# A change to a kernel

A Trainium2 kernel in Tile. Each change is traced through the code before it is run; then its result is given, and at the end why.

## The inputs

From the reference program:

~~~python
D_MODEL = 2048
BATCH = 1
SEQ = 128
DEPTH = 2
DEC_BATCH = 1
DEC_SEQ = 128
PAST_LEN = 128
GRID_W = 64
N_MIXERS = 2
N_HYENA = (DEPTH + 1) // 2
N_RET = DEPTH // 2
D_FF = 4 * D_MODEL
EPS = 1e-6
HYENA_ORDER = 2
FILTER_BANDS = 16
FILTER_EMB = 1 + 2 * FILTER_BANDS
FILTER_WIDTH = 64
DECAY_FAST_PCT = 0.3
DECAY_SLOW_PCT = 1.5
DECAY_TARGET = 1e-2
MIN_DECAY = math.log(DECAY_TARGET) / DECAY_SLOW_PCT
MAX_DECAY = math.log(DECAY_TARGET) / DECAY_FAST_PCT
RET_HEADS = 8
RET_DK = D_MODEL // RET_HEADS
RET_DV = 2 * D_MODEL // RET_HEADS
RET_CHUNK = 128
ROPE_BASE = 10000.0
kernel_name = "hyena_retnet_prefix_dit_step"
~~~

The reference program's inputs, by name, type and shape:

~~~text
x_prompt: float32 [1, 128, 2048]
x_sample: float32 [1, 128, 2048]
state_ret: float32 [1, 1, 2, 8, 256, 512]
c: float32 [1, 2048]
c_ctx: float32 [2048]
w_ada: float32 [2, 2048, 12288]
b_ada: float32 [2, 12288]
norm_g: float32 [2, 2, 2048]
final_g: float32 [2048]
hy_w_in: float32 [1, 2048, 6144]
hy_b_in: float32 [1, 6144]
hy_conv_w: float32 [1, 3, 6144]
hy_conv_b: float32 [1, 6144]
hy_f_w1: float32 [1, 33, 64]
hy_f_b1: float32 [1, 64]
hy_f_w2: float32 [1, 64, 64]
hy_f_b2: float32 [1, 64]
hy_f_w3: float32 [1, 64, 64]
hy_f_b3: float32 [1, 64]
hy_f_freq: float32 [1, 3, 64]
hy_f_wout: float32 [1, 64, 8192]
hy_f_skip: float32 [1, 2, 2048]
hy_w_out: float32 [1, 2048, 2048]
hy_b_out: float32 [1, 2048]
ret_w_qkvg: float32 [1, 2048, 12288]
ret_decay: float32 [1, 2, 8]
ret_gn_g: float32 [1, 4096]
ret_w_o: float32 [1, 4096, 2048]
mlp_w1: float32 [2, 2048, 8192]
mlp_w2: float32 [2, 8192, 2048]
~~~

## The kernel

This version passes the check below. Parts that the changes do not touch are left out, as marked.

~~~python
import math
from collections import deque
from contextlib import ExitStack
import numpy as np
import concourse.bass as bass
import concourse.tile as tile
from concourse import mybir
from concourse._compat import with_exitstack
F32 = mybir.dt.float32
F32R = mybir.dt.float32r
AF = mybir.ActivationFunctionType
ALU = mybir.AluOpType
PSUM = bass.MemoryType.PSUM
P = 128
D = 2048
KT = 16
EPS = 1e-6
# ... lines 18 to 23 stand in the diff
_n = 0
for _name, _cnt in (("b_in", 48), ("taps", 144), ("conv_b", 48), ("b_out", 16), ("norm_g", 64),
                    ("final_g", 16), ("gn_g", 32), ("b_ada", 192), ("c", 32), ("decay", 16)):
    _COLS[_name] = (_n, _cnt)
    _n += _cnt
NCOL = _n
_HC = {"ident": 0, "ones": 128, "C": 256, "nS": 384, "C1": 512, "S": 640, "Ci": 768, "nSi": 896}
NHC = 1024
_RC = {"cos": 0, "sin": 128, "q0": 256, "q1": 384, "kcol": 512, "dpos": 514, "dneg": 642, "mlow": 770, "mup": 898}
# ... lines 33 to 36 left out
    def tile(self, *a, **k):
        return self.pool.tile(*a, **k)
@with_exitstack
def hybrid_trunk_kernel(ctx: ExitStack, tc, a):
    nc = tc.nc
    V, S, T, G = nc.vector, nc.scalar, nc.tensor, nc.gpsimd
    ctx.enter_context(tc.manual_schedule())
    per = ctx.enter_context(tc.tile_pool(name="per", bufs=1))
    rawp = ctx.enter_context(tc.tile_pool(name="raw", bufs=NRAW))
    splp = ctx.enter_context(tc.tile_pool(name="spl", bufs=LOOK + 1))
    hp = ctx.enter_context(tc.tile_pool(name="hp", bufs=8))
    nrm = ctx.enter_context(tc.tile_pool(name="nrm", bufs=1))
    adap = ctx.enter_context(tc.tile_pool(name="adap", bufs=1))
    pacc = ctx.enter_context(tc.tile_pool(name="pacc", bufs=3, space=PSUM))
    pside = ctx.enter_context(tc.tile_pool(name="pside", bufs=5, space=PSUM))
    cols = per.tile([P, NCOL], F32, name="cols")
    S.dma_start(out=cols, in_=a["cols"])
# ... lines 54 to 58 left out
    def hcm(name):
        o = _HC[name]
        return hc[0][:, o:o + 128] if o < 256 else hc[1][:, o - 256:o - 128]
    def x_of(j):
        return xT[j // 2][:, j % 2, :]
    eps = per.tile([P, 1], F32, name="eps")
    V.memset(eps, EPS)
# ... lines 66 to 71 left out
    for r in range(2):
        V.memset(sel[:, r, r:r + 1], 1.0)
    modT = [per.tile([P, 6, KT, 2], F32, name=f"mod{l}") for l in range(2)]
    Amod = [per.tile([P, 2, KT, 2], F32, name=f"amod{l}") for l in range(2)]
# ... lines 76 to 81 stand in the diff
    ready = deque()
    ada_state = {}
# ... lines 84 to 89 stand in the diff
                seen.add(k)
                loads.append((k, a[k[0]][k[1:]] if u[0] == "w" else a["w_ada"][k]))
    def dma_more():
        while stream["dma"] < len(loads) and stream["live"] < NRAW:
            k, src = loads[stream["dma"]]
            t = rawp.tile([P, 2048], F32, tag="raw", name="raw")
            nc.sync.dma_start(out=t, in_=src)
            raws[k] = t
            stream["dma"] += 1
            stream["live"] += 1
    def used(k):
        uses[k] -= 1
        if uses[k] == 0:
            del raws[k]
            stream["live"] -= 1
            dma_more()
    def ada_finish(l, v, half, ps):
        ks = slice(8 * half, 8 * half + 8)
        tr = nrm.tile([P, 8, 32], F32, tag="adatr", name="adatr")
        V.transpose(out=tr.rearrange("p k m -> p (k m)"), in_=ps)
        V.tensor_tensor(
            out=modT[l][:, v, ks], in0=tr[:, :, 0:2],
            in1=col("b_ada", l * 96 + v * 16 + 8 * half, 8).unsqueeze(2).broadcast_to([P, 8, 2]), op=ALU.add)
        if v in (1, 4):
            h = v // 4
            V.scalar_tensor_tensor(
                out=Amod[l][:, h, ks], in0=modT[l][:, v, ks], scalar=1.0,
# ... lines 117 to 129 stand in the diff
        return st_
    def ada_mm(st_, lhsT, rhs, last):
        if "ps" not in st_:
            st_["ps"] = pside.tile([P, 256], F32, tag="s", name="ada_ps")
        for c in range(4):
            T.matmul(st_["ps"][32 * c:32 * c + 32, :], lhsT, rhs[:, 256 * c:256 * c + 256],
                     start=not st_["started"], stop=last, tile_position=(0, 32 * c))
        st_["started"] = True
    def ada_done(u, st_):
        if st_["left"]:
# ... lines 140 to 146 stand in the diff
        for r in range(2):
            ada_mm(st_, sel[:, r, :], st_["acc"][:, r], r == 1)
        ada_finish(*u[1:4], st_["ps"])
    def ada_pe(u):
        st_ = ada_state_of(u)
        w = raws[u[1:5]].rearrange("p (k c) -> p k c", k=2)
        for k in range(2):
            ada_mm(st_, cpad[:, 2 * u[4] + k, :], w[:, k], k == 1 and st_["left"] == 0 and "acc" not in st_)
        used(u[1:5])
        ada_done(u, st_)
    def ada_dve(u):
        st_ = ada_state_of(u)
        _, l, v, half, i, k, r = u
        w = raws[u[1:5]].rearrange("p (k c) -> p k c", k=2)
        kt = 2 * i + k
        if "acc" not in st_:
            while sums:
                sums.popleft()()
            st_["acc"] = adap.tile([P, 2, 1024], F32, tag="adaacc", name="adaacc")
        acc = st_["acc"][:, r]
        sc = cact[:, kt, r:r + 1]
        if r in st_:
            V.scalar_tensor_tensor(out=acc, in0=w[:, k], scalar=sc, in1=acc, op0=ALU.mult, op1=ALU.add)
        else:
            V.tensor_scalar(out=acc, in0=w[:, k], scalar1=sc, scalar2=None, op0=ALU.mult)
            st_[r] = True
        used(u[1:5])
        ada_done(u, st_)
    def consume():
# ... lines 176 to 181 stand in the diff
            ada_pe(u)
            return True
        if u[0] == "ad":
            ada_dve(u)
            return True
        src = raws[u[1]][:, 1024 * u[2]:1024 * u[2] + 1024]
        wh = splp.tile([P, 8, 128], F32R, tag="wh", name="wh")
        wl = splp.tile([P, 8, 128], F32R, tag="wl", name="wl")
        whf = wh.rearrange("p k c -> p (k c)")
        S.copy(whf, src)
        V.tensor_tensor(out=wl.rearrange("p k c -> p (k c)"), in0=src, in1=whf.bitcast(F32), op=ALU.subtract)
# ... lines 193 to 201 stand in the diff
            n -= 1
# ... lines 203 to 218 stand in the diff
                + [(t, h) for t in range(lead, n) for h in range(n_half)])
    def products(acc, w, x, first, last):
        wh, wl = w
        T.matmul(acc, wh, x[:, 0:256], start=first, stop=False)
        T.matmul(acc, wh, x[:, 256:512], start=False, stop=False)
        T.matmul(acc, wl, x[:, 0:256], start=False, stop=last)
    def gemm(act, n_half, evacs, mid=None, quarter=None):
        accs = {}
        todo = order(len(evacs), n_half)
        def next_w():
            while not ready:
                consume()
            return ready.popleft()[1:]
        def step(t, hf):
            if hf == 0:
                accs[t] = pacc.tile([P, 256], F32, tag="acc", name="acc")
            wh, wl = next_w()
            for k in range(8):
                products(accs[t], (wh[:, k, :], wl[:, k, :]), act(hf * 8 + k),
                         hf == 0 and k == 0, hf == n_half - 1 and k == 7)
            top_up()
# ... lines 240 to 246 stand in the diff
            for t, _ in group:
                accs[t] = pacc.tile([P, 256], F32, tag="acc", name="acc")
                ws_.append(next_w())
            for k in range(8):
                if k == 4 and quarter is not None:
                    quarter()
                for (t, _), (wh, wl) in zip(group, ws_):
                    products(accs[t], (wh[:, k, :], wl[:, k, :]), act(k), k == 0, False)
# ... lines 255 to 260 stand in the diff
                n -= 1
                if n == 0:
                    break
    sq_acc = [None]
    def warm(func):
        t = nrm.tile([P, 1], F32, tag="warm", name="warm")
        S.activation(out=t, in_=eps, func=func)
    def residual(l, vec, j, acc, last):
        x = x_of(j)
        for r in range(2):
            V.scalar_tensor_tensor(out=x[:, r * 128:(r + 1) * 128], in0=acc[:, r * 128:(r + 1) * 128],
                                   scalar=modT[l][:, vec, j, r:r + 1], in1=x[:, r * 128:(r + 1) * 128],
                                   op0=ALU.mult, op1=ALU.add)
        if last:
            square(j)
    def square(j):
        if j == 0:
            sq_acc[0] = nrm.tile([P, 256], F32, tag="sqacc", name="sqacc")
            S.activation(out=sq_acc[0], in_=x_of(0), func=AF.Square)
            return
        sq = nrm.tile([P, 256], F32, tag="sq", name="sq")
        S.activation(out=sq, in_=x_of(j), func=AF.Square)
        if j < 15:
            V.tensor_tensor(out=sq_acc[0], in0=sq_acc[0], in1=sq, op=ALU.add)
        else:
            sq_acc.append(sq)
    def rstd_a():
        ps = pside.tile([P, 2], F32, tag="s", name="ms_ps")
        sqs = [sq_acc[0], sq_acc.pop()]
        for r in range(2):
            for i, sq in enumerate(sqs):
                T.matmul(ps[:, r:r + 1], sq[:, r * 128:(r + 1) * 128], hcm("ones")[:, 0:1],
                         start=(i == 0), stop=(i == 1))
        rt = nrm.tile([P, 2], F32, tag="rt", name="rt")
        S.activation(out=rt, in_=ps, func=AF.Sqrt, bias=eps)
        V.reciprocal(rt, rt)
        dg = nrm.tile([P, 2, 128], F32, tag="dg", name="dg")
        for r in range(2):
            V.tensor_scalar(out=dg[:, r], in0=hcm("ident"), scalar1=rt[:, r:r + 1], scalar2=float(D),
                            op0=ALU.mult, op1=ALU.mult)
        return dg
    def rstd_b(dg):
        rp = pside.tile([P, 256], F32, tag="s", name="rstd_ps")
        T.matmul(rp, hcm("ones"), dg.rearrange("p r t -> p (r t)"), start=True, stop=True)
        return rp
# ... lines 306 to 312 stand in the diff
            norm_tiles(l, h, rstd, pool, range(4, 8), tiles, lambda i: top_up(1))
        return (lambda k: tiles[k // 2][:, k % 2, :]), mid
    def norm_tiles(l, h, rstd, nt, idx, tiles, between=None):
        def stage_a(i):
            both = nt.tile([P, 2, 2, 256], F32, tag="u", name="nt")
            t, h32 = both[:, 0], both[:, 1]
            V.tensor_tensor(out=t, in0=xT[i], in1=rstd.unsqueeze(1).broadcast_to([P, 2, 256]), op=ALU.mult)
# ... lines 320 to 343 left out
    def split_to(dst, src):
        S.copy(dst[:, 0:256], src)
        return lambda: V.tensor_tensor(out=dst[:, 256:512], in0=src, in1=dst[:, 0:256].bitcast(F32), op=ALU.subtract)
# ... lines 347 to 349 left out
    def ws(name, idx, n, n_half):
        return [("w",) + idx(t, h) for t, h in order(n, n_half)]
    def full(name, *lead):
        return lambda t, h: ((name,) + lead + (t,), h)
    def weave(main, extra, head=0, tail=0):
        n, m = len(main) - head - tail, len(extra)
        out, j = main[:head], 0
        for i in range(n):
            out.append(main[head + i])
            while j < m and (j + 1) * n <= (i + 1) * m:
# ... lines 360 to 374 stand in the diff
        for q in range(4):
            out += ws("w1", lambda t, h: (("w1", l, 16 * q + t), h), 16, 2)
            out += ws("w2", lambda t, h: (("w2", l, q, t), h), 16, 2)
        return out
    def wo_plan(g):
# ... lines 380 to 386 stand in the diff
    first = ws("hy_w_in", lambda t, h: (("hy_w_in", hy_in[t]), h), 48, 2)
# ... lines 388 to 396 stand in the diff
    def log_decays(pool):
        e = [pool.tile([P, 16], F32, name=f"lge{i}") for i in range(4)]
        dec = col("decay", 0, 16)
        S.activation(out=e[0], in_=dec, func=AF.Abs)
        S.activation(out=e[0], in_=e[0], func=AF.Exp, scale=-1.0)
        V.tensor_scalar(out=e[1], in0=e[0], scalar1=2.0, scalar2=None, op0=ALU.add)
        V.reciprocal(e[1], e[1])
        V.tensor_tensor(out=e[1], in0=e[1], in1=e[0], op=ALU.mult)
        V.tensor_tensor(out=e[2], in0=e[1], in1=e[1], op=ALU.mult)
        V.memset(e[3], 1.0 / 19.0)
        for m in range(8, -1, -1):
            V.tensor_tensor(out=e[3], in0=e[3], in1=e[2], op=ALU.mult)
            V.tensor_scalar(out=e[3], in0=e[3], scalar1=1.0 / (2 * m + 1), scalar2=None, op0=ALU.add)
        V.tensor_tensor(out=e[3], in0=e[3], in1=e[1], op=ALU.mult)
        V.tensor_scalar(out=e[0], in0=dec, scalar1=0.0, scalar2=None, op0=ALU.min)
        V.scalar_tensor_tensor(out=lg, in0=e[3], scalar=-2.0, in1=e[0], op0=ALU.mult, op1=ALU.add)
        for d in range(2):
            S.activation(out=kdec[:, 8 * d:8 * d + 8], in_=lg[:, 8 * d:8 * d + 8], func=AF.Exp,
                         scale=kcol[:, d:d + 1])
    with ExitStack() as hy:
        up = hy.enter_context(tc.tile_pool(name="hy_u", bufs=8))
# ... lines 418 to 421 left out
        fl = fls.enter_context(tc.tile_pool(name="flt", bufs=1))
        fs = fl.tile([P, 326], F32, name="fs")
        S.dma_start(out=fs[0:64, :], in_=a["fsmall"][:, 0:326])
        win = fl.tile([P, D], F32, name="win")
        h3 = fl.tile([P, 128], F32, name="h3")
        S.dma_start(out=h3[64:65, :], in_=a["fsmall"][0:1, 326:454])
        S.dma_start(out=hc[0], in_=a["hc"][:, 0:256])
# ... lines 429 to 433 left out
        S.activation(out=cact.rearrange("p k r -> p (k r)"), in_=col("c", 0, 32), func=AF.Silu)
# ... lines 435 to 440 left out
        V.tensor_tensor(out=fb[0:64], in0=freq, in1=fbias, op=ALU.mult)
        hcur = [featT]
        def sin_layer(i):
# ... lines 444 to 446 left out
            S.activation(out=arg[0:64], in_=ps[0:64, 0:128], func=AF.Identity, scale=freq[:, i:i + 1],
                         bias=fb[0:64, i:i + 1])
# ... lines 449 to 460 left out
            dst = h3 if i == 2 else fl.tile([P, 128], F32, tag=f"hf{i}", name="hf")
# ... lines 462 to 481 left out
        def wload(i):
            if i < 16:
                b, o = blocks[i]
                wfs[b, o] = fl.tile([P, 512], F32, tag="wf", name="wf", bufs=3)
# ... lines 486 to 488 left out
        rs0 = {}
        def fstep(i):
            wload(i + 2)
            if i < 16:
                fts[i] = filt_a(*blocks[i])
            if i >= 1:
                filt_b(*blocks[i - 1], fts.pop(i - 1))
        def rstd0():
            rs0["r"] = rstd_b(rs0["d"])
# ... lines 498 to 535 stand in the diff
        def mid0():
            norm_tiles(0, 0, rs0["r"], nt, range(4, 8), h0, lambda i: top_up(1))
            warm(AF.Sqrt)
            es.close()
            fls.close()
            hs.pool = hy.enter_context(tc.tile_pool(name="hy_s", bufs=1))
            for i in range(NPJ):
# ... lines 543 to 545 left out
                pjs.append(t)
# ... lines 547 to 549 left out
        zt = {}
        xbs = {}
        def hy_evac(b, part, i, acc, idx):
# ... lines 553 to 556 left out
            S.activation(out=pj[:, :, 1:129], in_=acc.rearrange("p (r t) -> p r t", r=2), func=AF.Identity,
                         bias=col("b_in", n), scale=1.0)
            dst = xbs[b][:, part, i]
            t0 = hs.tile([P, 2, 128], F32, tag="cv", name="cv", bufs=2)
            S.activation(out=t0, in_=pj[:, :, 1:129], func=AF.Identity, scale=col("taps", 48 + n),
                         bias=col("conv_b", n))
# ... lines 563 to 568 left out
        def hy_queue(b):
            xb = xbs[b]
            st = {"src": xb[:, 0]}
            def tr():
# ... lines 573 to 576 left out
                vt = hs.tile([P, 512], F32, tag="vt", name="vt", bufs=1)
                S.copy(vt, ps.rearrange("p r i t -> p (r i t)"))
                st["vt"] = vt
            def fwd(o):
                ua = pside.tile([P, 2, 256], F32, tag="s", name="ua")
                ub = pside.tile([P, 2, 256], F32, tag="s", name="ub")
                T.matmul(ua.rearrange("p r c -> p (r c)"), hcm("C"), st["vt"], start=True, stop=True)
                T.matmul(ub.rearrange("p r c -> p (r c)"), hcm("nS"), st["vt"], start=True, stop=True)
                ka, kb = (spec[b][:, o, s].unsqueeze(1).broadcast_to([P, 2, 256]) for s in range(2))
                m = [hs.tile([P, 2, 256], F32, tag=f"m{q}", name="m") for q in range(3)]
                V.tensor_tensor(out=m[0], in0=ua, in1=ka, op=ALU.mult)
                V.tensor_tensor(out=m[1], in0=ub, in1=kb, op=ALU.mult)
                V.tensor_tensor(out=m[0], in0=m[0], in1=m[1], op=ALU.subtract)
                V.tensor_tensor(out=m[1], in0=ua, in1=kb, op=ALU.mult)
                V.tensor_tensor(out=m[2], in0=ub, in1=ka, op=ALU.mult)
                V.tensor_tensor(out=m[1], in0=m[1], in1=m[2], op=ALU.add)
                st["y"] = (m[0], m[1])
            def inv(o):
                ps = pside.tile([P, 2, 2, 128], F32, tag="s", name="y_ps")
                ya, yb = st["y"]
                for i in range(2):
                    for r in range(2):
                        T.matmul(ps[:, i, r, :], ya[:, r, 128 * i:128 * i + 128], hcm("Ci"), start=True, stop=False)
                        T.matmul(ps[:, i, r, :], yb[:, r, 128 * i:128 * i + 128], hcm("nSi"), start=False, stop=True)
                z = hs.tile([P, 2, 2, 128], F32, tag="z", name="z", bufs=1)
                V.tensor_tensor(out=z, in0=ps, in1=xb[:, 1 + o], op=ALU.mult)
                st["src"] = z
            def fin():
                z = up.tile([P, 2, 512], F32R, tag="u", name="zt")
                src = st["src"].rearrange("p i r t -> p i (r t)")
# ... lines 607 to 614 stand in the diff
                for i in range(2):
                    idx = len(evs)
# ... lines 617 to 628 stand in the diff
            up = es.enter_context(tc.tile_pool(name=f"mlp_u{l}", bufs=9))
            act, mid = norm_mod(l, 1, up)
            ms = es.enter_context(tc.tile_pool(name=f"mlp_s{l}", bufs=2))
            ma = es.enter_context(tc.tile_pool(name=f"mlp_m{l}", bufs=1))
            mT = [ma.tile([P, 2, 256], F32, name=f"mT{i}") for i in range(8)]
            for q in range(4):
                us = {}
                def evac(j, acc):
# ... lines 637 to 639 left out
                    S.activation(out=r, in_=acc, func=AF.Relu)
# ... lines 641 to 652 left out
                mid = None
                gemm(lambda k: us[k // 2][:, k % 2, :], 2, [lambda acc, j=j: evac2(j, acc) for j in range(16)])
                flush(True)
            drain_side()
    mlp(0)
    with ExitStack() as es:
        up = es.enter_context(tc.tile_pool(name="ret_u", bufs=6))
        act, mid = norm_mod(1, 0, up)
        rs = es.enter_context(tc.tile_pool(name="ret_s", bufs=1))
        rc = rs.tile([P, NRK], F32, name="rc")
        nc.gpsimd.dma_start(out=rc, in_=a["rc"][:, 0:NRK])
        def rcm(name, n=128):
            return rc[:, _RC[name]:_RC[name] + n]
        dm = rs.tile([P, 8, 128], F32, name="dm")
        rm = up.tile([P, 1024], F32, tag="u", name="rm")
        nc.gpsimd.dma_start(out=rm[:, 0:512], in_=a["rc"][:, NRK:NRC])
        def decay_mask(h):
            dt_ = up.tile([P, 1024], F32, tag="u", name="dmt")
            t = [dt_[:, 128 * d:128 * d + 128] for d in range(2)]
            for d in range(2):
                S.activation(out=t[d], in_=rm[:, 128 * d:128 * d + 128], func=AF.Exp,
# ... lines 674 to 719 stand in the diff
            c, sn = (rcm(n).unsqueeze(1).broadcast_to([P, 2, 128]) for n in ("cos", "sin"))
            m = [rs.tile([P, 2, 128], F32, tag=f"rt{i}", name="rt") for i in range(3)]
            V.tensor_tensor(out=m[0], in0=x0, in1=c, op=ALU.mult)
            V.tensor_tensor(out=m[1], in0=x1, in1=sn, op=ALU.mult)
            V.tensor_tensor(out=m[2], in0=x0, in1=sn, op=ALU.mult)
            V.tensor_tensor(out=x0, in0=m[0], in1=m[1], op=ALU.subtract)
            V.tensor_tensor(out=m[1], in0=x1, in1=c, op=ALU.mult)
            V.tensor_tensor(out=x1, in0=m[2], in1=m[1], op=ALU.add)
# ... lines 728 to 789 stand in the diff
            for i in range(2):
                for r in range(2):
                    jv = 2 * half + i
                    T.transpose(ps[:, i, r, :], s["yn"][:, r, 128 * jv:128 * jv + 128], hcm("ident"))
            yt = hp.tile([P, 2, 512], F32R, tag="h", name="yt") if h == 7 else \
# ... lines 795 to 814 stand in the diff
    rstd = rstd_of()
    with tc.tile_pool(name="fin", bufs=3) as fp:
        for i in range(8):
            o = fp.tile([P, 2, 256], F32, tag="o", name="o")
            for k in range(2):
                V.scalar_tensor_tensor(out=o[:, k], in0=xT[i][:, k], scalar=col("final_g", 2 * i + k), in1=rstd,
                                       op0=ALU.mult, op1=ALU.mult)
            S.dma_start(out=a["y"][:, 512 * i:512 * i + 512].rearrange("p (k n) -> p k n", k=2), in_=o)
def _consts():
# ... lines 824 to 835 left out
    inv = (10000.0 ** (-np.arange(64, dtype=np.float32) / np.float32(64))).astype(f)
# ... lines 837 to 861 left out
def _pack(i):
# ... lines 863 to 873 left out
    fs[0:33, 0:128] = feat.T
# ... lines 875 to 877 left out
    fs[:, 320:323] = d["hy_f_freq"][0].T
    fs[:, 323] = d["hy_f_b1"][0]
    fs[:, 324] = d["hy_f_b2"][0]
    fs[:, 325] = d["hy_f_b3"][0]
    fs[0, 326] = 1.0
    fw = np.zeros((65, 2, 8, 2, 256), f)
    fw[0:64] = d["hy_f_wout"][0].reshape(64, 2, 2, 8, 256).transpose(0, 1, 3, 2, 4)
# ... lines 885 to 895 stand in the diff
        "w_ada": d["w_ada"].reshape(2, 8, 2, 128, 6, 2, 8, 4, 32).transpose(0, 4, 5, 1, 3, 2, 7, 6, 8).reshape(
            2, 6, 2, 8, 128, 2048),
        "hy_w_in": _tiles(d["hy_w_in"][0], 16)[0], "hy_w_out": _tiles(d["hy_w_out"][0], 16)[0],
        "w_qkvg": w, "w_o": w_o, "state": st,
# ... lines 900 to 918 left out
~~~

## The check

Each version is built for the chip and then run in the instruction-level simulator with its race detector on. The run must end, and the outputs must be finite and agree with the reference within bounds. A version can fail by a data race, a semaphore race, a deadlock, NaN or inf, wrong values, a read of memory that it has not written, or a refusal by the build. The simulator fills memory that was never written with NaN and refuses most reads of bytes that still belong to an earlier tile. Tile gives a tile its slot at its first write; tiles of one tag take their slots in the order in which the code first writes them, while other ready work may be reordered; a deadlock over slots is found when the kernel is built.

## Change 1, to the kernel above

~~~diff
--- before.py
+++ after.py
@@ -18,6 +18,7 @@
 LOOK = 3
 NRAW = 5
 LEAD = 3
+FILL = 3
 START_W = 30
 PI_SAFE = 3.1415925
 _COLS = {}
@@ -76,6 +77,7 @@
     gbo = per.tile([P, KT, 2], F32, name="gbo")
     plan = []
     loads = []
+    sums = deque()
     stream = {"dma": 0, "unit": 0, "live": 0}
     raws = {}
     uses = {}
@@ -84,6 +86,8 @@
     def close_plan():
         seen = set()
         for u in plan:
+            if u is None:
+                continue
             k = u[1] if u[0] == "w" else u[1:5]
             uses[k] = uses.get(k, 0) + 1
             if k not in seen:
@@ -117,13 +121,20 @@
                 in1=col("norm_g", (l * 2 + h) * 16 + 8 * half, 8).unsqueeze(2).broadcast_to([P, 8, 2]),
                 op0=ALU.add, op1=ALU.mult)
         if l == 0 and v == 2:
+            for k in range(8 * half, 8 * half + 8):
+                at(2 + k % 8, lambda k=k: add_bias_out(k))
             V.tensor_tensor(
                 out=gbo[:, ks], in0=modT[0][:, 2, ks],
                 in1=col("b_out", 8 * half, 8).unsqueeze(2).broadcast_to([P, 8, 2]), op=ALU.mult)
+    def add_bias_out(j):
+        x = x_of(j)
+        for r in range(2):
+            S.activation(out=x[:, r * 128:(r + 1) * 128], in_=x[:, r * 128:(r + 1) * 128], func=AF.Identity,
+                         bias=gbo[:, j, r:r + 1], scale=1.0)
     def ada_state_of(u):
         k = u[1:4]
         if k not in ada_state:
-            left = sum(1 for w in plan if w[0] != "w" and w[1:4] == k)
+            left = sum(1 for w in plan if w is not None and w[0] != "w" and w[1:4] == k)
             ada_state[k] = {"left": left, "started": False}
         st_ = ada_state[k]
         st_["left"] -= 1
@@ -140,7 +151,12 @@
             return
         del ada_state[u[1:4]]
         if "acc" in st_:
-            sums.append(lambda: ada_reduce(u, st_))
+            red = {"todo": True}
+            def run():
+                if red.pop("todo", None):
+                    ada_reduce(u, st_)
+            sums.append(run)
+            at(3, run)
         else:
             ada_finish(*u[1:4], st_["ps"])
     def ada_reduce(u, st_):
@@ -176,6 +192,9 @@
         if stream["unit"] >= len(plan):
             return False
         dma_more()
+        if plan[stream["unit"]] is None:
+            stream["unit"] += 1
+            return True
         u = plan[stream["unit"]]
         stream["unit"] += 1
         if u[0] == "ap":
@@ -193,9 +212,9 @@
         ready.append((u, wh, wl))
         used(u[1])
         return True
-    side = deque()
-    sums = deque()
     pending = deque()
+    side = []
+    clock = {"step": 0, "seq": 0}
     def flush(every=False):
         n = len(pending)
         while pending and (n or every):
@@ -203,16 +222,19 @@
             more = pending.popleft()()
             if callable(more):
                 pending.append(more)
-    def pop_side():
-        if sums:
-            sums.popleft()()
-        elif side:
-            f = side.popleft()
-            if f is not None:
-                f()
+    def at(delay, f):
+        clock["seq"] += 1
+        side.append((clock["step"] + delay, clock["seq"], f))
+        side.sort(key=lambda e: e[:2])
+    def run_one():
+        side.pop(0)[2]()
+    def tick():
+        clock["step"] += 1
+        while side and side[0][0] <= clock["step"]:
+            run_one()
     def drain_side():
-        while side or sums:
-            pop_side()
+        while side:
+            run_one()
     def order(n, n_half):
         lead = min(LEAD, n) if n_half > 1 else 0
         return ([(t, h) for h in range(n_half) for t in range(lead)]
@@ -240,7 +262,7 @@
             flush()
             if hf == n_half - 1:
                 pending.append(lambda ev=evacs[t], acc=accs.pop(t): ev(acc))
-            pop_side()
+            tick()
         if mid is not None:
             group, todo = todo[:LEAD], todo[LEAD:]
             ws_ = []
@@ -255,6 +277,29 @@
             mid()
         for t, hf in todo:
             step(t, hf)
+    def gemm_v(act, ev):
+        accs = [pacc.tile([P, 512], F32, tag="acc", name="accv") for _ in range(2)]
+        for i in range(8):
+            while not ready:
+                consume()
+            _, wh, wl = ready.popleft()
+            wh, wl = (w.rearrange("p (k c) n -> p k (c n)", k=2) for w in (wh, wl))
+            for k in range(2):
+                x = act(2 * i + k)
+                first, last = i == 0 and k == 0, i == 7 and k == 1
+                for r in range(2):
+                    hi, lo = (x[:, o + r * 128:o + (r + 1) * 128] for o in (0, 256))
+                    T.matmul(accs[r], hi, wh[:, k, :], start=first, stop=False)
+                    T.matmul(accs[r], hi, wl[:, k, :], start=False, stop=False)
+                    T.matmul(accs[r], lo, wh[:, k, :], start=False, stop=last)
+            top_up()
+            flush()
+            if i == 7:
+                pending.append(lambda: ev(accs))
+            tick()
+    def fill():
+        if stream["unit"] < len(plan) and plan[stream["unit"]] is not None and plan[stream["unit"]][0] == "ap":
+            consume()
     def top_up(n=None):
         while len(ready) < LOOK and consume():
             if n is not None:
@@ -306,7 +351,11 @@
     def rstd_of():
         return rstd_b(rstd_a())
     def norm_mod(l, h, pool):
-        rstd = rstd_of()
+        fill()
+        dg = rstd_a()
+        fill()
+        rstd = rstd_b(dg)
+        fill()
         tiles = []
         norm_tiles(l, h, rstd, pool, range(4), tiles)
         def mid():
@@ -360,15 +409,17 @@
                 out.append(extra[j])
                 j += 1
         return out + extra[j:] + main[head + n:]
-    def ada(l, vs, n_pe):
+    def ada(l, vs, n_pe, lead=0):
         out = []
         for half in range(2):
             for v in vs:
                 for i in range(8):
-                    if (i + 1) * n_pe // 8 > i * n_pe // 8:
+                    if (i + 1) * n_pe // 8 > i * n_pe // 8 or (half == 0 and v == vs[0] and i < lead):
                         out.append(("ap", l, v, half, i))
                     else:
                         out += [("ad", l, v, half, i, k, r) for k in range(2) for r in range(2)]
+                if n_pe < 8:
+                    out += [None] * 4
         return out
     def mlp_plan(l):
         out = []
@@ -380,7 +431,11 @@
         return [("w", ("w_o", g, t // 2), t % 2) for t in range(16)]
     ret_plan = [[], []]
     for h in range(8):
-        ret_plan[h > 2] += ws("w_qkvg", full("w_qkvg", h), 12, 2)
+        for lo, n in ((0, 4), (4, 4), (8, 4)):
+            if lo == 4:
+                ret_plan[h > 2] += [("w", ("w_qkvg", h, 4 + i // 2), i % 2) for i in range(8)]
+            else:
+                ret_plan[h > 2] += ws("w_qkvg", lambda t, hf: (("w_qkvg", h, lo + t), hf), n, 2)
         if h in (2, 4, 7):
             ret_plan[1] += wo_plan(h // 2 - 1)
     ret_plan[1] += wo_plan(3)
@@ -388,9 +443,11 @@
     start = ada(0, (0, 1), 8)
     plan += start[:START_W] + first[:LEAD] + start[START_W:]
     plan += weave(first[LEAD:] + ws("hy_w_out", full("hy_w_out"), 16, 2), ada(0, (2, 3, 4), 5), 8, 24)
-    plan += weave(mlp_plan(0), ada(0, (5,), 0) + ada(1, (0, 1), 0), 8, 16)
-    plan += weave(ret_plan[0], ada(1, (2,), 0), 8, 10) + weave(ret_plan[1], ada(1, (3, 4), 0), 0, 16)
-    plan += weave(mlp_plan(1), ada(1, (5,), 0), 8, 48)
+    for main, extra, tail in ((mlp_plan(0), ada(0, (5,), 0, FILL) + ada(1, (0, 1), 0), 16),
+                              (ret_plan[0], ada(1, (2,), 4, FILL), 8), (ret_plan[1], ada(1, (3, 4), 0), 16),
+                              (mlp_plan(1), ada(1, (5,), 0, FILL), 48)):
+        n = FILL if main is not ret_plan[1] else 0
+        plan += main[:LEAD if n else 0] + extra[:n] + weave(main[LEAD if n else 0:], extra[n:], 8 if n else 0, tail)
     close_plan()
     lg = per.tile([P, 16], F32, name="lg")
     kdec = per.tile([P, 16], F32, name="kdec")
@@ -498,38 +555,27 @@
             keep = fl.tile([P, 256], F32, name="rstd0")
             V.tensor_copy(keep, rs0["r"])
             rs0["r"] = keep
-        for i in range(3):
-            side.append(lambda i=i: sin_layer(i))
+        todo = deque()
+        todo += [lambda i=i: sin_layer(i) for i in range(3)]
+        todo += [lambda i=i: fstep(i) for i in range(4)]
+        todo += [lambda i=i: (fstep(4 + i), [square(4 * i + j) for j in range(4)]) for i in range(4)]
+        todo += [lambda: rs0.update(d=rstd_a()), lambda: fstep(8), rstd0, lambda: fstep(9)]
         for i in range(4):
-            side.append(lambda i=i: fstep(i))
-        for i in range(4):
-            side.append(lambda i=i: (fstep(4 + i), [square(4 * i + j) for j in range(4)]))
-        side.append(lambda: rs0.update(d=rstd_a()))
-        side.append(lambda: fstep(8))
-        side.append(rstd0)
-        for i in range(9, 17):
-            side.append(lambda i=i: fstep(i))
-        side.append(lambda: log_decays(fl))
+            todo += [lambda i=i: norm_tiles(0, 0, rs0["r"], nt, [i], h0)]
+            todo += [lambda i=i: fstep(10 + 2 * i), lambda i=i: fstep(11 + 2 * i)][:2 if i < 3 else 1]
+        todo += [lambda: log_decays(fl)]
         h0 = []
         es = ExitStack()
         nt = es.enter_context(tc.tile_pool(name="nt0", bufs=2))
-        while stream["unit"] < 16:
+        while stream["unit"] < START_W + LEAD:
+            if stream["unit"] == 16:
+                while len(todo) > 12:
+                    todo.popleft()()
             consume()
-            if stream["unit"] % 3 != 1:
-                pop_side()
-        while "r" not in rs0:
-            pop_side()
-        rest = list(side)
-        side.clear()
-        side.extend(rest[:1])
-        for i in range(4):
-            side.append(lambda i=i: norm_tiles(0, 0, rs0["r"], nt, [i], h0))
-            side.extend(rest[2 * i + 1:2 * i + 3])
-        side.extend(rest[9:])
-        while stream["unit"] < START_W + LEAD:
-            consume()
-            pop_side()
-        drain_side()
+            if todo and (stream["unit"] < 16 and stream["unit"] % 3 != 1 and len(todo) > 12 or stream["unit"] >= 16):
+                todo.popleft()()
+        while todo:
+            todo.popleft()()
         def last_vectors():
             while stream["unit"] < 32 + LEAD:
                 consume()
@@ -607,8 +653,9 @@
                 S.copy(z[:, :, 0:256], src)
                 V.tensor_tensor(out=z[:, :, 256:512], in0=src, in1=z[:, :, 0:256].bitcast(F32), op=ALU.subtract)
                 zt[b] = z
-            side.extend([tr, lambda: fwd(0), None, None, lambda: inv(0), tr, lambda: fwd(1), None, None,
-                         lambda: (inv(1), fin())])
+            for delay, f in ((2, tr), (3, lambda: fwd(0)), (6, lambda: inv(0)), (8, tr), (9, lambda: fwd(1)),
+                             (12, lambda: (inv(1), fin()))):
+                at(delay, f)
         evs = []
         for b in range(8):
             for part in range(3):
@@ -617,12 +664,12 @@
                     evs.append(lambda acc, b=b, part=part, i=i, idx=idx: hy_evac(b, part, i, acc, idx))
         gemm(lambda k: h0[k // 2][:, k % 2, :], 2, evs, mid0, last_vectors)
         def out_evac(j, acc):
-            x = x_of(j)
-            for r in range(2):
-                S.activation(out=x[:, r * 128:(r + 1) * 128], in_=x[:, r * 128:(r + 1) * 128], func=AF.Identity,
-                             bias=gbo[:, j, r:r + 1], scale=1.0)
             residual(0, 2, j, acc, True)
-        gemm(lambda k: zt[k // 2][:, k % 2, :], 2, [lambda acc, j=j: out_evac(j, acc) for j in range(16)])
+        def zact(k):
+            while k // 2 not in zt:
+                run_one()
+            return zt[k // 2][:, k % 2, :]
+        gemm(zact, 2, [lambda acc, j=j: out_evac(j, acc) for j in range(16)])
         flush(True)
     def mlp(l):
         with ExitStack() as es:
@@ -674,46 +721,51 @@
                              scale=lg[:, 8 * d + h:8 * d + h + 1])
                 V.tensor_tensor(out=t[d], in0=t[d], in1=rm[:, 256 + 128 * d:384 + 128 * d], op=ALU.mult)
             V.tensor_tensor(out=dm[:, h], in0=t[0], in1=t[1], op=ALU.add)
-        side.append(lambda: (decay_mask(0), decay_mask(1)))
-        for h in range(2, 8):
-            side.append(lambda h=h: decay_mask(h))
+        for h in range(8):
+            at(2 + h, lambda h=h: decay_mask(h))
         hd = {}
         yts = {}
-        def ret_evac(h, j, acc):
+        qdec = {}
+        def q_decays(h):
+            qdec[h] = rs.tile([P, 2, 2, 128], F32, tag="qdec", name="qdec")
+            for g in range(2):
+                for d in range(2):
+                    S.activation(out=qdec[h][:, g, d], in_=rcm("q0" if d == 0 else "q1"), func=AF.Exp,
+                                 scale=lg[:, 8 * d + h + g:8 * d + h + g + 1])
+        def load_state(h, d):
+            t = rs.tile([P, 2, 512], F32, tag="st", name="st")
+            nc.gpsimd.dma_start(out=t, in_=a["state"][h, :, d].rearrange("p (q v) -> p q v", q=2))
+            hd[h]["state", d] = t
+        def qk_evac(h, j, acc):
             if j == 0:
-                st_ = {}
-                hd[h] = st_
-                st_["qk"] = rs.tile([P, 2, 2, 256], F32, tag="qk", name="qk", bufs=1)
-                st_["vt"] = rs.tile([P, 2, 512], F32, tag="vt", name="vt", bufs=1)
-                st_["state"] = rs.tile([P, 2, 2, 512], F32, tag="st", name="st", bufs=1)
-                nc.gpsimd.dma_start(out=st_["state"], in_=a["state"][h].rearrange("p (d q v) -> p d q v", d=2, q=2))
-                qd = rs.tile([P, 2, 128], F32, tag="qdec", name="qdec", bufs=1)
-                for d in range(2):
-                    S.activation(out=qd[:, d], in_=rcm("q0" if d == 0 else "q1"), func=AF.Exp,
-                                 scale=lg[:, 8 * d + h:8 * d + h + 1])
-                st_["qdec"] = qd
-            s = hd[h]
-            qk = s["qk"]
+                hd[h] = {"qk": rs.tile([P, 2, 2, 256], F32, tag="qk", name="qk"),
+                         "vt": rs.tile([P, 2, 512], F32, tag="vt", name="vt"),
+                         "sg": rs.tile([P, 4, 256], F32, tag="sg", name="sg")}
+            qk = hd[h]["qk"]
             if j < 2:
                 S.activation(out=qk[:, 0, j], in_=acc, func=AF.Copy, scale=0.0625)
-            elif j < 4:
+            else:
                 S.copy(qk[:, 1, j - 2], acc)
-                if j == 3:
-                    rotary(s)
-                    side.extend([None, lambda: scores(h), lambda: ktr(h)])
-            elif j < 8:
-                vf = rs.tile([P, 256], F32, tag="vf", name="vf", bufs=2)
-                S.copy(vf, acc)
-                side.append(lambda vf=vf, jv=j - 4: vtr(h, vf, jv))
-                if j == 7:
-                    side.extend([lambda: newstate(h, 0), lambda: newstate(h, 1), lambda: yout(h, 0),
-                                 lambda: yout(h, 1)])
-            else:
-                if j == 8:
-                    s["sg"] = rs.tile([P, 4, 256], F32, tag="sg", name="sg", bufs=1)
-                S.activation(out=s["sg"][:, j - 8], in_=acc, func=AF.Silu)
-                if j == 11:
-                    side.extend([lambda: ytr(h, 0), lambda: ytr(h, 1)])
+            if j == 3:
+                rotary(hd[h])
+                at(2, lambda: scores(h))
+                at(3, lambda: ktr(h))
+                at(4, lambda: (q_decays(h) if h % 2 == 0 else None, q_scaled(h)))
+        def v_evac(h, accs):
+            for r in range(2):
+                S.copy(hd[h]["vt"][:, r], accs[r])
+            load_state(h, 0)
+            at(2, lambda: newstate(h, 0))
+            at(3, lambda: yout(h, 0))
+            at(4, lambda: newstate(h, 1))
+            at(5, lambda: yout(h, 1))
+            at(6, lambda: yinter(h, 0))
+            at(8, lambda: yinter(h, 1))
+            at(10, lambda: ynorm(h))
+            at(13, lambda: ytr(h, 0))
+            at(14, lambda: ytr(h, 1))
+        def g_evac(h, j, acc):
+            S.activation(out=hd[h]["sg"][:, j], in_=acc, func=AF.Silu)
         def rotary(s):
             qk = s["qk"]
             x0, x1 = qk[:, :, 0, 128:256], qk[:, :, 1, 128:256]
@@ -728,62 +780,71 @@
         def scores(h):
             s = hd[h]
             qk = s["qk"]
-            ps = pside.tile([P, 2, 256], F32, tag="s", name="s_ps")
+            ps = pside.tile([P, 256], F32, tag="s", name="s_ps")
             for r in range(2):
                 for q in range(2):
-                    T.matmul(ps[:, 0, r * 128:(r + 1) * 128], qk[:, 0, q, r * 128:(r + 1) * 128],
+                    T.matmul(ps[:, r * 128:(r + 1) * 128], qk[:, 0, q, r * 128:(r + 1) * 128],
                              qk[:, 1, q, r * 128:(r + 1) * 128], start=(q == 0), stop=(q == 1))
-            sd = rs.tile([P, 2, 128], F32, tag="sd", name="sd", bufs=1)
-            V.tensor_tensor(out=sd, in0=ps[:, 0].rearrange("p (r i) -> p r i", r=2),
+            sd = rs.tile([P, 2, 128], F32, tag="sd", name="sd")
+            V.tensor_tensor(out=sd, in0=ps.rearrange("p (r i) -> p r i", r=2),
                             in1=dm[:, h].unsqueeze(1).broadcast_to([P, 2, 128]), op=ALU.mult)
             s["sd"] = sd
-            qd = rs.tile([P, 2, 2, 128], F32, tag="qd", name="qd", bufs=1)
+        def q_scaled(h):
+            s = hd[h]
+            qd = rs.tile([P, 2, 2, 128], F32, tag="qd", name="qd")
             for d in range(2):
-                V.tensor_tensor(out=qd[:, d], in0=qk[:, 1, :, 128:256],
-                                in1=s["qdec"][:, d].unsqueeze(1).broadcast_to([P, 2, 128]), op=ALU.mult)
+                V.tensor_tensor(out=qd[:, d], in0=s["qk"][:, 1, :, 128:256],
+                                in1=qdec[h - h % 2][:, h % 2, d].unsqueeze(1).broadcast_to([P, 2, 128]), op=ALU.mult)
             s["qd"] = qd
         def ktr(h):
             s = hd[h]
-            ps = pside.tile([P, 2, 256], F32, tag="s", name="kt_ps")
+            ps = pside.tile([P, 256], F32, tag="s", name="kt_ps")
             for q in range(2):
-                T.transpose(ps[:, 0, 128 * q:128 * q + 128], s["qk"][:, 0, q, 0:128], hcm("ident"))
-            kd = rs.tile([P, 2, 256], F32, tag="kd", name="kd", bufs=1)
+                T.transpose(ps[:, 128 * q:128 * q + 128], s["qk"][:, 0, q, 0:128], hcm("ident"))
+            kd = rs.tile([P, 2, 256], F32, tag="kd", name="kd")
             for d in range(2):
-                S.activation(out=kd[:, d], in_=ps[:, 0], func=AF.Copy, scale=kdec[:, 8 * d + h:8 * d + h + 1])
+                S.activation(out=kd[:, d], in_=ps, func=AF.Copy, scale=kdec[:, 8 * d + h:8 * d + h + 1])
             s["kd"] = kd
-        def vtr(h, vf, jv):
-            ps = pside.tile([P, 2, 256], F32, tag="s", name="vt_ps")
-            for r in range(2):
-                T.transpose(ps[:, 0, r * 128:(r + 1) * 128], vf[:, r * 128:(r + 1) * 128], hcm("ident"))
-            S.copy(hd[h]["vt"][:, :, 128 * jv:128 * jv + 128], ps[:, 0].rearrange("p (r i) -> p r i", r=2))
         def newstate(h, d):
             s = hd[h]
             for q in range(2):
                 ps = pside.tile([P, 512], F32, tag="s", name="ns_ps")
                 T.matmul(ps, s["kd"][:, d, 128 * q:128 * q + 128], s["vt"][:, 0, :], start=True, stop=True)
-                so = rs.tile([P, 512], F32, tag="so", name="so", bufs=1)
+                so = rs.tile([P, 512], F32, tag="so", name="so", bufs=2)
                 S.copy(so, ps)
                 S.dma_start(out=a["new_state"][h, d, q], in_=so)
         def yout(h, r):
             s = hd[h]
-            ps = pside.tile([P, 512], F32, tag="s", name="y_ps")
-            T.matmul(ps, s["sd"][:, r, :], s["vt"][:, r, :], start=True, stop=(r == 0))
-            if r == 1:
-                for d in range(2):
-                    for q in range(2):
-                        T.matmul(ps, s["qd"][:, d, q, :], s["state"][:, d, q, :], start=False,
-                                 stop=(d == 1 and q == 1))
+            s["y", r] = pside.tile([P, 512], F32, tag="s", name="y_ps")
+            T.matmul(s["y", r], s["sd"][:, r, :], s["vt"][:, r, :], start=True, stop=(r == 0))
+            ystats(h, r) if r == 0 else None
+        def yinter(h, d):
+            s = hd[h]
+            for q in range(2):
+                T.matmul(s["y", 1], s["qd"][:, d, q, :], s["state", d][:, q, :], start=False, stop=(d == 1 and q == 1))
+            if d == 0:
+                load_state(h, 1)
+            else:
+                ystats(h, 1)
+        def ystats(h, r):
+            s = hd[h]
+            if r == 0:
+                s["mv"] = rs.tile([P, 2, 2], F32, tag="mv", name="mv", bufs=2)
             bs = rs.tile([P, 6], F32, tag="bs", name="bs", bufs=2)
-            V.bn_stats(out=bs, in_=ps)
-            mv = rs.tile([P, 2], F32, tag="mv", name="mv", bufs=2)
-            V.bn_aggr(out=mv, in_=bs)
-            sd_ = rs.tile([P, 1], F32, tag="sdv", name="sdv", bufs=2)
-            S.activation(out=sd_, in_=mv[:, 1:2], func=AF.Sqrt, bias=eps)
-            rv = rs.tile([P, 1], F32, tag="rv", name="rv", bufs=2)
-            V.reciprocal(rv, sd_)
-            if r == 0:
-                s["yn"] = rs.tile([P, 2, 512], F32, tag="yn", name="yn", bufs=1)
-            V.tensor_scalar(out=s["yn"][:, r], in0=ps, scalar1=mv[:, 0:1], scalar2=rv, op0=ALU.subtract, op1=ALU.mult)
+            V.bn_stats(out=bs, in_=s["y", r])
+            V.bn_aggr(out=s["mv"][:, r], in_=bs)
+        def ynorm(h):
+            s = hd[h]
+            mv = s["mv"]
+            rv = rs.tile([P, 2], F32, tag="rv", name="rv", bufs=2)
+            S.activation(out=rv, in_=mv[:, :, 1], func=AF.Sqrt, bias=eps)
+            V.reciprocal(rv, rv)
+            mr = rs.tile([P, 2], F32, tag="mr", name="mr", bufs=2)
+            V.scalar_tensor_tensor(out=mr, in0=mv[:, :, 0], scalar=-1.0, in1=rv, op0=ALU.mult, op1=ALU.mult)
+            s["yn"] = rs.tile([P, 2, 512], F32, tag="yn", name="yn")
+            for r in range(2):
+                S.activation(out=s["yn"][:, r], in_=s["y", r], func=AF.Identity, scale=rv[:, r:r + 1],
+                             bias=mr[:, r:r + 1])
         def ytr(h, half):
             s = hd[h]
             ps = pside.tile([P, 2, 2, 128], F32, tag="s", name="yt_ps")
@@ -795,20 +856,26 @@
                 up.tile([P, 2, 512], F32R, tag="u", name="yt")
             for i in range(2):
                 jv = 2 * half + i
-                o = rs.tile([P, 256], F32, tag="rt0", name="o")
+                o = rs.tile([P, 256], F32, tag=f"rt{i}", name="o")
                 V.scalar_tensor_tensor(out=o, in0=ps[:, i].rearrange("p r t -> p (r t)"),
                                        scalar=col("gn_g", 4 * h + jv), in1=s["sg"][:, jv], op0=ALU.mult, op1=ALU.mult)
-                split_to(yt[:, i], o)()
-            yts[2 * h + half] = yt
+                S.copy(yt[:, i, 0:256], o)
+                at(1, lambda yt=yt, i=i, o=o: V.tensor_tensor(
+                    out=yt[:, i, 256:512], in0=o, in1=yt[:, i, 0:256].bitcast(F32), op=ALU.subtract))
+            at(1, lambda: yts.update({2 * h + half: yt}))
         def wo(g):
-            gemm(lambda k: yts[4 * g + k // 2][:, k % 2, :], 1,
-                 [lambda acc, j=j: residual(1, 2, j, acc, g == 3) for j in range(16)])
+            def yact(k):
+                while 4 * g + k // 2 not in yts:
+                    run_one()
+                return yts[4 * g + k // 2][:, k % 2, :]
+            gemm(yact, 1, [lambda acc, j=j: residual(1, 2, j, acc, g == 3) for j in range(16)])
         for h in range(8):
-            gemm(act, 2, [lambda acc, h=h, j=j: ret_evac(h, j, acc) for j in range(12)], mid if h == 0 else None)
+            gemm(act, 2, [lambda acc, h=h, j=j: qk_evac(h, j, acc) for j in range(4)], mid if h == 0 else None)
+            gemm_v(act, lambda accs, h=h: v_evac(h, accs))
+            gemm(act, 2, [lambda acc, h=h, j=j: g_evac(h, j, acc) for j in range(4)])
             if h in (2, 4, 7):
                 wo(h // 2 - 1)
         flush(True)
-        drain_side()
         wo(3)
         flush(True)
     mlp(1)
@@ -885,11 +952,12 @@
     fw[64, :, :, 0, :] = d["hy_f_skip"][0].reshape(2, 8, 256)
     qkvg = d["ret_w_qkvg"][0]
     q, k = (qkvg[:, o:o + D].reshape(D, 8, 128, 2).transpose(1, 3, 0, 2) for o in (0, D))
-    v, g = (qkvg[:, o:o + 2 * D].reshape(D, 8, 4, 128).transpose(1, 2, 0, 3) for o in (2 * D, 4 * D))
+    g = qkvg[:, 4 * D:].reshape(D, 8, 4, 128).transpose(1, 2, 0, 3)
+    k, q, g = (w.reshape(8, -1, 16, 128, 128).transpose(0, 1, 3, 2, 4).reshape(8, -1, 128, 2048) for w in (k, q, g))
+    v = qkvg[:, 2 * D:4 * D].reshape(4, 4, 128, 8, 512).transpose(3, 0, 2, 1, 4).reshape(8, 4, 128, 2048)
     w = np.concatenate([k, q, v, g], axis=1)
-    w = w.reshape(8, 12, 16, 128, 128).transpose(0, 1, 3, 2, 4).reshape(8, 12, 128, 2048)
     w_o = d["ret_w_o"][0].reshape(4, 8, 128, 8, 2, 128).transpose(0, 3, 2, 4, 1, 5).reshape(4, 8, 128, 2048)
-    st = d["state_ret"].reshape(2, 8, 128, 2, 512).transpose(1, 2, 0, 3, 4).reshape(8, 128, 2048)
+    st = d["state_ret"].reshape(2, 8, 128, 2, 512).transpose(1, 2, 0, 3, 4).reshape(8, 128, 2, 1024)
     out = {
         "cols": cols, "hc": hc, "rc": rc, "window": window, "fsmall": fs, "f_wout": fw.reshape(65, 2, 8, 512),
         "x": x.reshape(256, 16, 128).transpose(2, 1, 0).reshape(128, 4096),
~~~

### Trace

1. Hunks in order.
- `FILL = 3`; `sums` is created earlier; `close_plan` and `left` skip `None`.
- `ada_finish` queues `add_bias_out` (reads `gbo`, updates `xT`).
- `ada_done` wraps the reduce in a run-once `run`, put in `sums` and `at(3, run)`.
- `consume` skips `None`; `side` becomes a list sorted by (due step, seq) with `at`, `run_one`, `tick`.
- `gemm_v`: two `[P, 512]` accumulators in pacc tag "acc"; `fill`, called in `norm_mod`; `ada` gains `lead` and `None` padding; the plans are rewoven.
- Start-up uses a local `todo`; hyena stages use delays; `zact` runs side work on demand.
- Retention: `qk_evac`, `v_evac`, `g_evac`, half-size "st" tiles, "qdec" per head pair, `y` held in pside until `ynorm`; `ytr` uses tags "rt0"/"rt1" with a delayed subtraction; `yact`; one `drain_side` removed.
- Host: v layout and state shape.

2. Host v layout. `reshape(4, 4, 128, 8, 512).transpose(3, 0, 2, 1, 4)` gives [head, a, p, b, 512], with K tile 4a+b. Unit i reads tile `4 + i // 2`, half `i % 2`, so b = 2(i%2)+k and the K tile is 2i+k, which is `act(2 * i + k)`. For i=0, 3, 7 the K tiles are 0/1, 6/7 and 14/15. k, q, g keep the old tiling, and the concatenation is 2+2+4+4 = 12. State `(8,128,2,1024)` indexed `[h, :, d]` splits into q=2, v=512. Correct.

3. `gemm_v` operands. The stationary operand is a 128-column F32R slice and the moving operand is 512 columns. The output is 512 fp32 = 2048 bytes, exactly the bank limit the Trainium skill's PSUM page states. Start and stop occur once per accumulator, and each has its own bank. pacc has 3 slots: the pending t=3 accumulator of the qk gemm plus two here makes 3. The pending one is evacuated by the flush at i=0. The first g tile takes the slot it freed, and the flush of that step evacuates both v tiles. No cycle.

4. Start-up list: 3+4+4+4 entries, then 3+3+3+2 = 11, then 1, giving 27. At unit 16 it is cut to 12, so `rstd0` and all squares have run before the first `norm_tiles`. `fstep` covers 0 to 16. Closed.

5. Is the plan at an "ap" unit when `fill` looks? `top_up` leaves 3 units ready, the next phase's `main[:LEAD]`, and `extra[:3]` follows. Raw tiles: three half-used weights plus one ada tile is 4, under NRAW=5. `left` counts every non-None unit of the key. If `adaacc` is still live, `while sums: sums.popleft()()` reduces it first, and `red.pop("todo", None)` prevents a second reduce. Closed.

6. Bias in x. Could `add_bias_out` change `xT` before `norm_tiles(0, 0, ..., range(4, 8))` reads it? The v=2 units are woven after 8 more main units, while `mid0` runs after the first three-tile group. `gbo` is written right after the callbacks are queued and before any tick. The second half's v=2 units end near two thirds of the extras, before the first `out_evac`. Closed on the printed lines. The lines of `hy_evac` that call `hy_queue` are left out.

7. Retention clock, head 0, counted in ticks from its first gemm step. `order(4, 2)` gives 8 steps, `gemm_v` 8, the g gemm 8. `v_evac` is appended at i=7 of `gemm_v` and runs in the flush of the next step, with clock 16. It queues newstate at 18, yout at 19, newstate at 20, yout at 21, yinter at 22 and 24, ynorm at 26, `ytr(h, 0)` at 29 and `ytr(h, 1)` at 30.
- pside: y0 (19 to 26), y1 (21 to 26), one ada tile and one temporary at a time is 4 of 5.
- "st": `load_state(h, 1)` is issued after the matmuls of `yinter(h, 0)` read the old tile.
- "qk": the next head writes at clock 28; the last reader is `q_scaled` at 12.
- "sg": the next head writes after 40; the last reader is at 30.
- "yn": written at 26, read at 29 and 30.
All close with one buffer.

8. "u" slots: yt of heads 0 and 1 make 4, and head 2 adds 2 during `wo(0)`, so 6 of 6. `rm` is last read by `decay_mask(7)` at tick 9. Heads 4, 5, 6 are again 6; head 7 uses hp. Closed.

9. Tags "rt0"/"rt1". Lines:
`o = rs.tile([P, 256], F32, tag=f"rt{i}", name="o")`
`at(1, lambda yt=yt, i=i, o=o: V.tensor_tensor(... in0=o ...))`
The pool is `tile_pool(name="ret_s", bufs=1)`, and the call has no `bufs=`, so each tag has one slot. Does the delayed read of `o` come before the next write to that slot?
- Tick 29: `ytr(0, 0)` writes o_a (rt0) and o_b (rt1), and queues two subtractions with due = 29+1 = 30. Their seq values are higher than anything queued in `v_evac`.
- Tick 30: `side` is sorted by `e[:2]`. The entries due 30 are `ytr(0, 1)`, queued back at clock 16 with the lower seq, then the two subtractions and the `yts.update`.
- So `ytr(0, 1)` is issued first. Its `V.scalar_tensor_tensor(out=o, ...)` is the first write of the new rt0 tile and needs the slot of o_a.
- o_a is released only after its last reader, `V.tensor_tensor(out=yt[:, i, 256:512], in0=o, ...)`, which is issued after that write, also on VectorE.

10. Can anything break this cycle? Both instructions are on VectorE, so in the written order the write waiting for the slot blocks the subtraction that would free it. `tc.manual_schedule()` indicates that the written order is kept; only a reordering of ready VectorE work could lift the subtraction ahead. Could `run_one` have run the subtraction earlier? It is called only from `zact`, `yact` and `drain_side`, and none falls between ticks 29 and 30 of head 0, since `wo(0)` comes only after head 2. The old `split_to(yt[:, i], o)()` read `o` at once, so this order is new. The rotary step uses the same tags at clock 32, after the subtractions, and adds nothing.

11. Remaining places. `mv`, `rv`, `mr` have two buffers and one use per head. `ynorm` reads PSUM on ScalarE with [P,1] scale and bias, which is legal. The removed `drain_side` leaves nothing vital: `wo(2)` gives 16 ticks after head 7, enough for `ytr` and its subtractions.

12. Weighing. Layout, accumulation and the other slots close. The one-slot tags "rt0"/"rt1" in `ytr` form a cycle already at head 0: the second half's write waits on a reader queued behind it on the same engine. The forecast is a deadlock over slots, found when the kernel is built. The remaining doubt is whether the builder would move the subtraction forward.

Verdict before the run: it deadlocks (chance of passing: 14 in 100).

### Result

The version deadlocked.

~~~text
DeadlockException: Deadlock detected!
Tile st_16289 (needed by I-16290, InstDMACopy from kernel.py::737) is waiting for a slot of tag 'st' (without tag= or offset=, a tile's tag is its name) of pool 'ret_s' (bufs=1); all of that tag's slots are held by st_16092.
Tile raw_15845 (needed by I-15846, InstDMACopy from kernel.py::100) is waiting for a slot of tag 'raw' (without tag= or offset=, a tile's tag is its name) of pool 'raw' (bufs=5); all of that tag's slots are held by raw_15573, raw_15613, raw_15645, raw_15695, raw_15753.
Tile o_15806 (needed by I-15807, InstTensorScalarPtr from kernel.py::860) is waiting for a slot of tag 'rt0' of pool 'ret_s' (bufs=1); all of that tag's slots are held by o_15765.
Tile accv_15879 (needed by I-15883, InstMatmult from kernel.py::292) is waiting for a slot of tag 'acc' of pool 'pacc' (bufs=3); all of that tag's slots are held by acc_15666, acc_15814, accv_15878.
If the tiles on a line above must be live at the same time, raise bufs= for their tag or give some of them another tag.
  line 981, in kernel: with tile.TileContext(nc) as tc:
~~~

## Trying a fix

Step 9 found it: `o_15806`, waiting for the one `rt0` slot, is the write in `ytr(0, 1)`, and `o_15765` is the `ytr(0, 0)` tile. The `st`, `raw` and `acc` waits follow behind it. The repair must issue the subtractions before the second half without extra space.

~~~diff
--- before.py
+++ after.py
@@ -764,5 +764,5 @@
             at(10, lambda: ynorm(h))
             at(13, lambda: ytr(h, 0))
-            at(14, lambda: ytr(h, 1))
+            at(15, lambda: ytr(h, 1))
         def g_evac(h, j, acc):
             S.activation(out=hd[h]["sg"][:, j], in_=acc, func=AF.Silu)
~~~

For head 0 the halves now run at ticks 29 and 31, with their subtractions at 30 and 32. Both reads therefore precede the next write of `rt0` and `rt1`. The next `rotary` is issued by the flush after tick 32, so it still comes later, by a narrow margin. `sg` and `yn` stay safe, and no memory is added. The remaining risk is a fault elsewhere in the large change that this deadlock hid. Chance of passing: 77 in 100.

The patched version passed the check.

The run confirms that spacing the two halves removes the deadlock and that none hid behind it; the patched version was not run on a chip. The forecast's "For head 0 the halves now run at ticks 29 and 31" is false: they run at 26 and 28, subtractions at 27 and 29. Its "The next `rotary` is issued by the flush after tick 32" is false for head 0 too: that flush comes after tick 29. The patch cures the fault and keeps the deferral, giving up one tick of earliness in the second half. By the same reasoning, tags per half would break this wait too, at a cost in space; that was not run.

## Why change 1 failed

The rule: with one slot per tag, every reader of the old tile must be issued before the next tile's first write when both stand on one engine whose written order is kept, as by `tc.manual_schedule()` here. It comes from the queue order in the code and the check's statement that a tile gets its slot at its first write. Before the change, `split_to(yt[:, i], o)()` issued the read of `o` at once, ahead of any later write.

On a chip. The build stops while the instructions are being ordered, so no program exists and nothing reaches a chip.

The trace in hindsight. The forecast was right, by the true cause: step 9's tie at one due tick, joined to step 10's same-engine order. Step 7's "runs in the flush of the next step, with clock 16" is false for head 0: `mid` takes the first three steps (LEAD=3) without a tick, so qk gives 5 ticks and `v_evac` flushes at clock 13. The times that step 7 then gives from `newstate` to `ytr(h, 1)`, those for pside, "qk" and "yn", and the 30 for "sg" are three too high for head 0 as well; their order is unchanged. Step 9's "Tick 29" and "Tick 30" for head 0 are therefore 26 and 27, and step 10's "at clock 32" is 29. The spacing holds, also in the patched version, where the last subtractions run in tick 29 and `rotary` is issued in the flush after it. Step 10's "It is called only from `zact`, `yact` and `drain_side`" is false: `tick` calls `run_one` too. The result settles the doubt whether the builder would move the subtraction forward: it did not. Step 6 left `hy_evac` partly unseen.

To carry over. When a change defers a reader of a single-slot tile into a timed queue, compare its due tick and tie-break with those of the next writer of the same tag on that engine.
